# A change to a kernel

A Trainium2 kernel in raw Bass. Each change is traced through the code before it is run; then its result is given, and at the end why.

## The inputs

From the reference program:

~~~python
D_MODEL = 1024
BATCH = 1
SEQ = 512
DEPTH = 2
DEC_BATCH = 8
DEC_SEQ = 8
PAST_LEN = 256
PAGE_SIZE = 128
HEAD_DIM = 64
N_MOBA_HEADS = 4
N_SWA_HEADS = 4
SWA_GROUPS = ((128, 1), (512, 4), (2048, 16))
N_SWA_GROUPS = len(SWA_GROUPS)
N_ATTN_HEADS = N_MOBA_HEADS + N_SWA_GROUPS * N_SWA_HEADS
ATTN_IN = 3 * N_ATTN_HEADS * HEAD_DIM
ATTN_OUT = (N_MOBA_HEADS + N_SWA_HEADS) * HEAD_DIM
MOBA_BLOCK = 256
MOBA_TOPK = 3
Q_BLOCK = 128
ROPE_THETA = 10000.0
GLA_HEADS = 4
GLA_DK = D_MODEL // 2 // GLA_HEADS
GLA_DV = D_MODEL // GLA_HEADS
GLA_RANK = 16
GLA_TAU = 16.0
GLA_CHUNK = 64
GLA_IN = 2 * GLA_HEADS * GLA_DK + 2 * GLA_HEADS * GLA_DV
D_FF = 2816
CONV_W = 3
N_EVEN = (DEPTH + 1) // 2
N_ODD = DEPTH // 2
DN_ALPHA = (2.0 * DEPTH) ** 0.25
DN_BETA = (8.0 * DEPTH) ** -0.25
LN_EPS = 1e-5
RMS_EPS = 1e-6
kernel_name = "moba_dilated_gla_convffn_deepnorm_step"
~~~

The reference program's inputs, by name, type and shape:

~~~text
x_prompt: float32 [1, 512, 1024]
x_sample: float32 [8, 8, 1024]
cache_moba_kv: float32 [1, 20, 128, 2, 4, 64]
state_swa0_kv: float32 [1, 8, 128, 2, 4, 64]
state_swa1_kv: float32 [1, 8, 256, 2, 4, 64]
state_swa2_kv: float32 [1, 8, 256, 2, 4, 64]
state_gla: float32 [1, 8, 4, 128, 256]
state_ffn_conv: float32 [2, 8, 2, 5632]
page_table: int32 [8, 2]
attn_w_in: float32 [1, 1024, 3072]
attn_w_out: float32 [1, 512, 1024]
gla_w_in: float32 [1, 1024, 3072]
gla_w_a1: float32 [1, 1024, 16]
gla_w_a2: float32 [1, 16, 512]
gla_b_a: float32 [1, 512]
gla_norm_g: float32 [1, 256]
gla_w_out: float32 [1, 1024, 1024]
ln_mix_g: float32 [2, 1024]
ln_mix_b: float32 [2, 1024]
ffn_w_up: float32 [2, 1024, 5632]
ffn_conv_w: float32 [2, 3, 5632]
ffn_conv_b: float32 [2, 5632]
ffn_w_down: float32 [2, 2816, 1024]
ln_ffn_g: float32 [2, 1024]
ln_ffn_b: float32 [2, 1024]
~~~

## The kernel

This version passes the check below. Parts that the changes do not touch are left out, as marked.

~~~python
from contextlib import ExitStack
import concourse.bass as bass
from concourse import mybir
F32 = mybir.dt.float32
F32R = mybir.dt.float32r
I32 = mybir.dt.int32
U8 = mybir.dt.uint8
ALU = mybir.AluOpType
ACT = mybir.ActivationFunctionType
AXX = mybir.AxisListType.X
P = 128
D = 1024
KD = D // P
NP = 512
SEQS, T_NEW = 8, 8
NS = SEQS * T_NEW
NT = NP + NS
TILES = [(0, P), (P, P), (2 * P, P), (3 * P, P), (NP, NS)]
NTILE = len(TILES)
PQ = NP // P
HALF = 512
SPLIT = NT // 2
PRE = NP - SPLIT
HD = 64
PAGE = 128
DFF = 2816
NJ = DFF // P
DOWN_GROUPS = [(k0, min(4, NJ - k0)) for k0 in range(0, NJ, 4)]
SIDE = 2 * SEQS + 4
UP_RUNS = [(1, 0), (0, 0), (1, 1), (0, 1)]
TAIL = 2 + 2 * SEQS
ALPHA = (2.0 * 2) ** 0.25
LN_EPS = 1e-5
RMS_EPS = 1e-6
ATT_SCALE = HD ** -0.5
GH, GK, GV = 4, 128, 256
NLEV = 7
TAU = 16.0
LOWEST = -3.0e38
GROUP_PAST = [256, 128, 256, 256]
GROUP_AT = [0, 320, 512, 832]
S_COLS = 1152
CACHE_BLOCK = [0, 2, 3, 5]
NBLK = 7
KEY_BLOCKS = []
# ... lines 46 to 49 left out
UNIT = 2048
UNITS = ([("attn_in", c, NTILE) for c in range(12)] + [("attn_out", c, NTILE) for c in range(2)]
# ... lines 52 to 55 left out
UNIT_NO = {(k, c): n for n, (k, c, _) in enumerate(UNITS)}
STEPS_BEFORE = [sum(s for _, _, s in UNITS[:n]) for n in range(len(UNITS) + 1)]
LOADS = 2
def steps_at(kind, c, t):
    return STEPS_BEFORE[UNIT_NO[(kind, c)]] + t + 1
PAIR = [(0, 0), (0, 1), (1, 0), (0, 2), (1, 1), (0, 3), (1, 2), (0, 4), (1, 3), (1, 4)]
NORM_UNITS = []
for k_, n_ in (("attn_out", 2), ("down0", 2 * len(DOWN_GROUPS)), ("gla_out", 4), ("down1", 2 * len(DOWN_GROUPS))):
    NORM_UNITS.append([UNIT_NO[(k_, c_)] for c_ in range(n_)])
PAIRED = {units_[-2] for units_ in NORM_UNITS}
def freed(n):
    return STEPS_BEFORE[n] + PAIR.index((0, NTILE - 1)) + 1 if n in PAIRED else STEPS_BEFORE[n + 1]
def norm_steps(stage):
    m = len(NORM_UNITS[stage])
    return [(c, t) for c in range(m - 2) for t in range(NTILE)] + [(m - 2 + a, t) for a, t in PAIR]
def norm_sums(stage):
    per_half = len(NORM_UNITS[stage]) // 2
    return [(c // per_half, t) for c, t in norm_steps(stage) if c % per_half == per_half - 1]
def unit_width(n):
    kind, c, _ = UNITS[n]
    if kind in ("down0", "down1"):
        return DOWN_GROUPS[c % len(DOWN_GROUPS)][1] * HALF
    return KD * P if kind == "gla_a1" else UNIT
LEV_WITH_SAMPLE = [l < 3 or l == NLEV for l in range(NLEV + 1)]
LEV_BEFORE = [sum(1 + w for w in LEV_WITH_SAMPLE[:l]) for l in range(NLEV + 2)]
LEV_ALL = LEV_BEFORE[-1]
LEV_FIRST = 6
HEAD_STEPS = PQ + SEQS
def levels_done(m):
    h, l = divmod(m, NLEV + 1)
    return h * LEV_ALL + LEV_BEFORE[l + 1]
def decayed_of(m):
    h, l = divmod(m, NLEV + 1)
    return None if l == NLEV else h * NLEV + l
LEVEL_STEPS = GH * (NLEV + 1)
def pieces_of(t, g):
    return g != 1 or t >= PQ - 1
ROPED = 3
# ... lines 94 to 98 left out
V_STORES = 16 * sum(pieces_of(t_, g_) for t_ in range(NTILE) for g_ in range(4))
class Count:
    def __init__(self, sem):
        self.sem, self.n = sem, 0
    def one(self):
        self.n += 1
        return 1
def build_program(nc, io):
    with ExitStack() as ctx:
        def sb(name, shape, dt=F32):
            return ctx.enter_context(nc.sbuf_tensor(name, shape, dt))
        def sem(name):
            return ctx.enter_context(nc.semaphore(name))
        SBUF_FIRST = 16512
        def at_place(name, shape, first, dt=F32):
            return nc.alloc_sbuf_tensor_at(name, shape, dt, offset=SBUF_FIRST + 4 * first)
        SLOT = NT + NS
# ... lines 116 to 121 left out
        ident = at_place("ident", [P, P], 27648)
# ... lines 123 to 132 left out
        ps = ctx.enter_context(nc.psum_tensor("ps", [P, 8, HALF], F32))
        TURN = (5, 6)
# ... lines 135 to 137 left out
        def cut(region, at, n):
            return region[:, at:at + n]
        gb = cut(arena, 21560, 2 * D).rearrange("p (a c) -> p a c", a=2)
        v_tok = cut(arena, 0, 5120).rearrange("p (t c) -> p t c", t=NTILE)
        qkT = cut(arena, 5120, 16 * NT).rearrange("p (c n) -> p c n", c=16)
        v_cache = v_cache_reg[:, :].rearrange("p (s b c) -> p s b c", s=4, b=NBLK)
        masks = cut(arena, 14336, 1792)
        MASK_AT = [0, 512, 768, 1280]
        s_buf = cut(arena, 16128, 3584).rearrange("p (b c) -> p b c", b=2)
        def score_at(qi, g):
            width = (qi + 1) * P
            return [0, 512, 512 + min(width, 256), 512 + min(width, 256) + width][g]
# ... lines 150 to 159 left out
        srd = small[:, 212:216].rearrange("p (n g) -> p n g", g=2)
# ... lines 161 to 167 left out
        pT = cut(x_reg, 1792, 14 * P).rearrange("p (b c) -> p b c", b=14)
        s_mask = cut(x_reg, 3584, S_COLS)
        kcT = [cut(region, 0, 14 * P).rearrange("p (a c) -> p a c", a=14) for region in (attn_side, attn_side2)]
        o_tok = cut(attn_side, 14 * P, 512)
# ... lines 172 to 203 left out
        g_t1 = cut(arena, 18304, NT)
        def pair_of(at, n):
            return [cut(gla_side, at + i * n, n) for i in range(2)]
        g_qb = pair_of(0, NT)
# ... lines 208 to 229 left out
        turned = sem("turned")
# ... lines 231 to 241 left out
        nm_ready = sem("nm_ready")
        probs = sem("probs")
        pv_done = sem("pv_done")
        o_ready = sem("o_ready")
        qz_ready = sem("qz_ready")
        k_cached = [sem(f"k_cached{i}") for i in range(2)]
        v_cached = sem("v_cached")
        smask_loaded = sem("smask_loaded")
        sc_done = sem("sc_done")
        s_norm = sem("s_norm")
        spv_done = sem("spv_done")
        soT_ready = sem("soT_ready")
        x_again = sem("x_again")
        gb_loaded = sem("gb_loaded")
        z_read = sem("z_read")
        ln_var = sem("ln_var")
        ln_root = sem("ln_root")
        ln_done = sem("ln_done")
        side_loaded = sem("side_loaded")
        pads_zero = sem("pads_zero")
        ext_ready = sem("ext_ready")
# ... lines 263 to 292 left out
        TURNS_X = 2 * NTILE
        TURNS_QK = 4 * NTILE
        P_BLOCKS = [(qi + 1) + min(qi + 1, 2) + 2 * (qi + 1) for qi in range(PQ)]
        P_BATCH = [-(-b // 4) for b in P_BLOCKS]
        UP0 = TURNS_X + TURNS_QK
        K_BATCH = 4
        SP_BATCH = -(-len(KEY_BLOCKS) // 4)
        BATCH_BEFORE_SAMPLE = UP0 + 4 * sum(P_BATCH) + PQ
        BATCH_LN0 = BATCH_BEFORE_SAMPLE + 2 * (4 * K_BATCH + SP_BATCH) + 2
        BATCH_LN1 = BATCH_LN0 + TURNS_X
        BATCH_GLA = BATCH_LN1 + TURNS_X
        BATCH_Y = BATCH_GLA + 2 * GH
        BATCH_LN2 = BATCH_Y + TURNS_X + 2
        BATCH_O = [UP0 + 4 * sum(P_BATCH[:qi + 1]) + qi for qi in range(PQ)]
        LO_BATCHES = ([b for b in range(TURNS_X)] + BATCH_O
                      + [b0 + b for b0 in (BATCH_LN0, BATCH_LN1, BATCH_Y, BATCH_LN2) for b in range(TURNS_X)])
        def keys_turned(s):
            return BATCH_BEFORE_SAMPLE + (s + 1) * K_BATCH + (SP_BATCH if s > 4 else 0)
# ... lines 311 to 328 left out
        def of_unit(w, n, kn):
            return w[:, n % 2, 0:unit_width(n)].rearrange("p (k c) -> p k c", k=kn)
        @block.sync
        def _(sp):
            def load_unit(n):
                if n >= 2:
                    sp.wait_ge(lo_done, n - 1)
                for dst, src in unit_source(n):
                    sp.dma_start(dst, src).then_inc(raw_loaded[n % 2], 16)
            sp.dma_start(x_tok[:, 0:PQ, :], io["x_prompt"][0].rearrange("(t p) c -> p t c", p=P)).then_inc(x_loaded, 16)
            sp.dma_start(x_tok[0:NS, PQ, :], io["x_sample"].rearrange("s t c -> (s t) c")).then_inc(x_loaded, 16)
            load_unit(0)
            load_unit(1)
            sp.dma_start(page_ids[:, :], io["page_table"].rearrange("s (g o) -> o (s g)", o=1)).then_inc(pages_loaded, 16)
            for g in range(3):
                rows = io[f"state_swa{g}_kv"].shape[2]
                sp.dma_start(io[f"swa{g}_s"][0, :, 0:rows - T_NEW].rearrange("s r a h d -> s (r a h d)"),
                             io[f"state_swa{g}_kv"][0, :, T_NEW:rows].rearrange("s r a h d -> s (r a h d)")).then_inc(kv_stored, 16)
            for n in range(2, 14):
                load_unit(n)
# ... lines 349 to 352 left out
                def to(b, n):
                    return k_stage[s % 2][:, b:b + n, :] if what == 0 else v_cache[:, s % 4, b:b + n, :]
# ... lines 355 to 381 left out
            def load_ln(n, which, l):
                for a, v in enumerate((io[f"ln_{which}_g"], io[f"ln_{which}_b"])):
                    sp.dma_start(gb_of[n][:, a, :], v[l:l + 1, :].partition_broadcast(P)
                                 .rearrange("q o c -> q (o c)")).then_inc(gb_loaded, 16)
# ... lines 386 to 401 left out
            def ffn_down(l, extra):
                base = UNIT_NO[(f"down{l}", 0)]
                load_unit(base)
                load_unit(base + 1)
                sp.wait_ge(conv_step, (l + 1) * NJ * 13)
                load_ln(2 * l + 1, "ffn", l)
                for n in range(base + 2, base + 12 + extra):
                    load_unit(n)
            sp.wait_ge(soT_ready, 2)
            load_ln(0, "mix", 0)
            ffn_up(0)
# ... lines 413 to 443 left out
        def _(pe):
            batch = Count(turned)
            def turn(pieces):
                bank = TURN[batch.n % 2]
                if batch.n >= 2:
                    pe.wait_ge(turned_out, batch.n - 1)
                if batch.n - 2 in LO_BATCHES:
                    pe.wait_ge(x_lo, LO_BATCHES.index(batch.n - 2) + 1)
                for col, src in pieces:
                    rows, cols = src.shape
                    last = pe.transpose(ps[0:cols, bank, col:col + rows], src, ident[0:rows, 0:rows])
                last.then_inc(turned, batch.one())
            def turn_x(t):
                r0, n = TILES[t]
                for half in range(2):
                    turn([(j * P, x_tok[0:n, t, (half * 4 + j) * P:(half * 4 + j + 1) * P]) for j in range(4)])
            def unit_here(n):
                pe.wait_ge(lo_done, n + 1)
            def lo_here(stage_batch, n):
                pe.wait_ge(x_lo, LO_BATCHES.index(stage_batch) + n)
            def three_products(out, lhs, rhs, ks, first, last):
                for i in range(ks):
                    for a, b in ((0, 0), (0, 1), (1, 0)):
                        mm = pe.matmul(out, lhs(i, a), rhs(i, b), start=first and i == 0 and a + b == 0,
                                       stop=last and i == ks - 1 and a == 1)
                return mm
            def project(n, t, k0, kn, first, last):
                parts = xTh, xTl
                w = of_unit(w_hi, n, kn), of_unit(w_lo, n, kn)
                three_products(ps[:, t, :], lambda i, a: parts[a][:, k0 + i, t * P:(t + 1) * P],
                               lambda i, b: w[b][:, i, :], kn, first, last).then_inc(steps, 1)
# ... lines 475 to 478 left out
            def turn_rope(r):
                c, t = divmod(r, NTILE)
                n = TILES[t][1]
                pe.wait_ge(roped, r + 1)
                turn([(j * P, roped_buf[0:n, r % 3, j * P:(j + 1) * P]) for j in range(4)])
# ... lines 484 to 492 left out
                        pe.wait_ge(qk_read, (c - 1) * NTILE + t + 1)
                    elif not late:
                        pe.wait_ge(v_read, t + 1)
                    project(n, t, 4 * late, 4, not late, bool(late))
                    r = c * NTILE + t - 2
                    if late == (t >= 2) and 0 <= r < 4 * NTILE:
                        turn_rope(r)
            def head_rows(g, h):
                return slice(HD * (h % 2), HD * (h % 2) + HD), 2 * g + h // 2
            def scores(n):
                qi, h = divmod(n, 4)
                for g in range(4):
                    rows, c = head_rows(g, h)
                    k0 = max(0, qi - 1) * P if g == 1 else 0
                    if n >= 1:
                        pe.wait_ge(s_read, 4 * (n - 1) + g + 1)
                    elif g == 0:
                        pe.wait_ge(turned_out, UP0)
                        pe.wait_ge(qk_read, 4 * NTILE)
                        pe.wait_ge(v_read, 2 * NTILE)
                    pe.matmul(ps[:, g, 0:(qi + 1) * P - k0], qkT[rows, c, qi * P:(qi + 1) * P],
                              qkT[rows, 8 + c, k0:(qi + 1) * P], start=True, stop=True).then_inc(s_ready, 1)
            def prob_blocks(qi):
                out = []
                for g in range(4):
                    k0 = max(0, qi - 1) if g == 1 else 0
                    out += [(score_at(qi, g) + (kt - k0) * P, kt, g) for kt in range(k0, qi + 1)]
                return out
            def values(n):
                qi, h = divmod(n, 4)
                blocks = prob_blocks(qi)
                pe.wait_ge(probs, 2 * n + 2)
                for b0 in range(0, len(blocks), 4):
                    turn([(j * P, s_buf[:, n % 2, col:col + P]) for j, (col, _, _) in enumerate(blocks[b0:b0 + 4])])
                if n >= 2:
                    pe.wait_ge(o_ready, 2 * (n - 1))
                pe.wait_ge(turned_out, batch.n)
                bank = (4, 7)[n % 2]
                for merged in range(2):
                    mine = [i for i, b in enumerate(blocks) if (b[2] > 0) == bool(merged)]
                    for i in mine:
                        _, kt, g = blocks[i]
                        mm = pe.matmul(ps[:, bank, merged * P:merged * P + P], pT[:, i, :],
                                       v_tok[:, kt, (2 * g + h // 2) * P:(2 * g + h // 2 + 1) * P],
                                       start=i == mine[0], stop=i == mine[-1])
                mm.then_inc(pv_done, 1)
            def turn_o(qi):
                pe.wait_ge(o_ready, 8 * (qi + 1))
                turn([(j * P, o_tok[:, j * P:(j + 1) * P]) for j in range(4)])
            scores(0)
            for n in range(16):
                if n + 1 < 16:
                    scores(n + 1)
                values(n)
                if n % 4 == 3:
                    turn_o(n // 4)
            def turn_keys(s):
                pe.wait_ge(k_cached[s % 2], 80 * (s // 2 + 1))
                for b0 in range(0, 14, 4):
                    turn([(j * P, k_stage[s % 2][:, (b0 + j) % NBLK, (b0 + j) // NBLK * P:(b0 + j) // NBLK * P + P])
                          for j in range(min(4, 14 - b0))])
            turn_keys(0)
            pe.wait_ge(qz_ready, 1)
            for tile in range(2):
                for s4 in range(4):
# ... lines 558 to 561 left out
                    if s4 == 0:
                        pe.wait_ge(s_read, 64 + 4 * tile)
                    for g in range(4):
                        rows = slice(32 * s4, 32 * s4 + 32)
                        past = GROUP_PAST[g]
                        for pair in range(2):
                            b = pair * NBLK + CACHE_BLOCK[g]
                            pe.matmul(ps[rows, g, 0:past], qz[:, 2 * g + pair, s].rearrange("p h q -> p (h q)"),
                                      kcT[s % 2][:, b:b + past // P, :].rearrange("p b c -> p (b c)"),
                                      start=pair == 0, stop=pair == 1, tile_position=(0, 32 * s4))
                        for pair in range(2):
                            mm = pe.matmul(ps[rows, g, past:past + NS], qz[:, 2 * g + pair, s].rearrange("p h q -> p (h q)"),
                                           qkT[:, 8 + 2 * g + pair, NP:NT],
                                           start=pair == 0, stop=pair == 1, tile_position=(0, 32 * s4))
                    mm.then_inc(sc_done, 1)
                pe.wait_ge(s_norm, 2 * tile + 2)
                pe.wait_ge(v_cached, 320 * (tile + 1))
                for b0 in range(0, len(KEY_BLOCKS), 4):
                    turn([(j * P, s_buf[:, 0, col:col + kn]) for j, (col, kn, _, _) in enumerate(KEY_BLOCKS[b0:b0 + 4])])
                pe.wait_ge(turned_out, batch.n)
                if tile == 0:
                    pe.wait_ge(o_ready, 32)
                else:
                    pe.wait_ge(soT_ready, 1)
                for merged in range(2):
                    mine = [i for i, b in enumerate(KEY_BLOCKS) if (b[2] > 0) == bool(merged)]
                    mine = [i for i in mine if KEY_BLOCKS[i][3] is None] + [i for i in mine if KEY_BLOCKS[i][3] is not None]
                    for pair in range(2):
                        at = (2 * merged + pair) * P
                        for i in mine:
                            _, kn, g, cb = KEY_BLOCKS[i]
                            if cb is None:
                                mm = pe.matmul(ps[:, 4, at:at + P], v_tok[0:NS, PQ, g * 256 + pair * P:g * 256 + pair * P + P],
                                               pT[0:NS, i, :], start=i == mine[0], stop=False, skip_group_check=True)
                                continue
                            for s4 in range(4):
                                mm = pe.matmul(ps[:, 4, at + 32 * s4:at + 32 * s4 + 32], v_cache[:, s4, cb, pair * P:pair * P + P],
                                               pT[:, i, 32 * s4:32 * s4 + 32], start=False, stop=i == mine[-1],
                                               skip_group_check=True)
                mm.then_inc(spv_done, 1)
            pe.wait_ge(soT_ready, 2)
            lo_here(BATCH_O[PQ - 1], 1)
            def turn_sides(l):
                pe.wait_ge(side_loaded, 48 * (l + 1))
                for v in range(2):
                    turn([(j * SIDE, side[0:SIDE, (v * NJ + j) * P:(v * NJ + j + 1) * P]) for j in range(NJ)])
            def products_before_norm(stage, groups, before_tile=None):
                sums = norm_sums(stage)
                for c, t in norm_steps(stage):
                    n = NORM_UNITS[stage][c]
# ... lines 612 to 622 left out
            def after_ln(stage, tiles):
                for t in tiles:
                    pe.wait_ge(ln_done, stage * NTILE + t + 1)
                    turn_x(t)
            def run_here(m, stage, first_batch):
                if m == 0:
                    after_ln(stage, range(3))
                    lo_here(first_batch, 6)
                elif m == 1:
                    after_ln(stage, [3])
                elif m == 2:
                    after_ln(stage, [4])
                    pe.wait_ge(turned_out, first_batch + TURNS_X)
                    lo_here(first_batch, TURNS_X)
            def ffn(l):
                base = UNIT_NO[(f"up{l}", 0)]
                parts = xTh, xTl
                def up(j, u, first):
                    slot = (base + u) % 2
                    w = [part[:, slot, :].rearrange("p (v k c) -> p v k c", v=2, k=KD) for part in (w_hi, w_lo)]
                    pe.wait_ge(lo_done, j + (base + 1))
                    for m, (v, run) in enumerate(UP_RUNS):
                        if not first:
                            pe.wait_ge(ext_ready, j * 4 + (l * NJ * 4 - 3 + m))
                        else:
                            run_here(m, 2 * l, BATCH_LN2 if l else BATCH_LN0)
                        three_products(ps[:, m, 0:SPLIT], lambda k, a: w[a][:, v, k, :],
                                       lambda k, b: parts[b][:, k, run * SPLIT:(run + 1) * SPLIT], KD, True, True).then_inc(steps, 1)
                def turn_tail(j, u, first):
                    pe.wait_ge(tail_ready, j + (l * NJ + 1))
                    if not first:
                        pe.wait_ge(tail_out, j + (l * NJ - 1))
                    for v in range(2):
                        mm = pe.transpose(ps[0:TAIL, TURN[u], v * P:v * P + P], tl[:, u, v, :], ident[:, :])
                    mm.then_inc(tail_turned, 1)
                up(0, 0, True)
                up(1, 1, False)
# ... lines 660 to 668 left out
                def rows_here(c, t):
                    pe.wait_ge(h_lo, 2 * l * len(DOWN_GROUPS) + c + 1)
                products_before_norm(2 * l + 1, lambda c: [(4 * (c % 2), kn) for _, kn in DOWN_GROUPS], rows_here)
                pe.wait_ge(tail_out, (l + 1) * NJ)
            ffn(0)
            fm = Count(fm_read)
            def fm_banks(i):
                return i % 2, 2 + i % 2
            def feature_major(i, kn, lhs, rhs, done, bias_free=True):
                a, b = fm_banks(i)
                for k in range(kn):
                    pe.matmul(ps[:, a, 0:SPLIT], lhs(k), rhs(k, 0, SPLIT), start=k == 0, stop=k == kn - 1)
                for k in range(kn):
                    mm = pe.matmul(ps[:, b, 0:SPLIT], lhs(k), rhs(k, SPLIT, NT), start=k == 0, stop=k == kn - 1)
                mm.then_inc(done, 1)
            parts = xTh, xTl
            for c in range(GH):
# ... lines 686 to 688 left out
                for run in range(2):
                    for a in range(2):
# ... lines 691 to 695 left out
                        three_products(ps[:, 2 * run + a, 0:SPLIT], lambda k, p: w[p][:, k, a * P:(a + 1) * P],
                                       lambda k, p: parts[p][:, k, run * SPLIT:(run + 1) * SPLIT], KD, True, True).then_inc(steps, 1)
            n = UNIT_NO[("gla_a1", 0)]
            unit_here(n)
# ... lines 700 to 739 left out
            def turn_keys_of(h):
                pe.wait_ge(kz_ready, 3 * h + 1)
                turn([(c * P, g_kb[h % 2][:, c * P:(c + 1) * P]) for c in range(PQ)])
                turn([(0, g_kb[h % 2][:, NP:NT])])
            def state_product(h, i, lhs, rhs):
                n = h * HEAD_STEPS + i
                if n >= 4:
                    pe.wait_ge(gs_read, n - 3)
                pe.matmul(ps[:, n % 4, 0:GV], lhs, rhs, start=True, stop=True).then_inc(gs_done, 1)
            turn_keys_of(0)
            for h in range(GH):
# ... lines 751 to 754 left out
                for c in range(PQ):
# ... lines 756 to 761 left out
                    if c >= 1:
                        pe.wait_ge(gs_read, h * HEAD_STEPS + c)
                        mm = pe.matmul(ps[:, bank, 0:GV], g_qb[par][:, c * P:(c + 1) * P], g_state[(c - 1) % 2],
                                       start=False, stop=True)
                    mm.then_inc(go_done, 1)
                n = h * NTILE + PQ
                pe.wait_ge(go_read, n - 1)
# ... lines 769 to 773 left out
                for s in range(SEQS):
                    mm = pe.matmul(ps[0:NS, bank, 0:GV], g_qz[par][:, s, :], g_sst[par][:, s, :], start=False, stop=s == SEQS - 1)
                mm.then_inc(go_done, 1)
                for s in range(SEQS):
                    if s == 4 and h + 1 < GH:
                        turn_keys_of(h + 1)
                    state_product(h, PQ + s, g_kz[par][0:NS, s, :], vv)
            def turn_y(t):
                r0, n = TILES[t]
                pe.wait_ge(y_ready, t + 1)
                for half in range(2):
                    turn([(j * P, g_r[0:n, t, (half * 4 + j) * P:(half * 4 + j + 1) * P]) for j in range(4)])
# ... lines 786 to 788 left out
            def y_here(c, t):
                if c == 0:
                    if t + 2 < NTILE:
                        turn_y(t + 2)
                    pe.wait_ge(turned_out, BATCH_Y + 2 * t + 2)
                    lo_here(BATCH_Y, 2 * t + 2)
# ... lines 795 to 797 left out
        def _(act):
            batch = Count(turned_out)
            def take(dst, src_view, wait_more=None):
                act.wait_ge(turned, batch.n + 1)
                act.activation(dst, src_view(ps[:, TURN[batch.n % 2], :]), ACT.Copy).then_inc(turned_out, batch.one())
            def take_x(t):
                r0, n = TILES[t]
                for half in range(2):
                    take(xTh[:, half * 4:half * 4 + 4, r0:r0 + n],
                         lambda b: b.rearrange("p (j c) -> p j c", j=4)[:, :, 0:n])
            def split_hi(n):
                act.wait_ge(raw_loaded[n % 2], 16 * LOADS * (n // 2 + 1))
                if n >= 2:
                    act.wait_ge(steps, freed(n - 2))
                a = unit_width(n)
                act.activation(w_hi[:, n % 2, 0:a], raw[:, n % 2, 0:a], ACT.Copy).then_inc(hi_done, 1)
# ... lines 814 to 816 left out
            for n in range(12):
# ... lines 818 to 820 left out
                for t in range(NTILE):
                    if c >= 4 and late:
                        rows = TILES[t][1]
                        act.wait_ge(steps, steps_at("attn_in", n, t))
                        act.activation(v_tok[0:rows, t, (c - 4) * HALF:(c - 3) * HALF], ps[0:rows, t, :], ACT.Copy).then_inc(v_read, 1)
                    r = c * NTILE + t - 2
                    if late == (t >= 2) and 0 <= r < 4 * NTILE:
# ... lines 828 to 831 left out
            def exps(n):
                qi = n // 4
                width = (qi + 1) * P
                sbuf = s_buf[:, n % 2]
                act.wait_ge(nm_ready, n + 1)
                act.activation(sbuf[:, 0:width], sbuf[:, 0:width], ACT.Exp, bias=nm[:, n, 0:1], scale=ATT_SCALE,
                               accum_out=den[:, n, 0:1]).then_inc(probs, 1)
                end = score_at(qi, 3) + width
                act.activation(sbuf[:, 512:end], sbuf[:, 512:end], ACT.Exp, bias=nm[:, n, 1:2], scale=ATT_SCALE,
                               accum_out=den[:, n, 1:2]).then_inc(probs, 1)
            def take_probs(n):
                nblk = P_BLOCKS[n // 4]
                if n >= 1:
                    act.wait_ge(pv_done, n)
                for b0 in range(0, nblk, 4):
                    k = min(4, nblk - b0)
                    take(pT[:, b0:b0 + k, :], lambda b: b.rearrange("p (j c) -> p j c", j=4)[:, 0:k, :])
            exps(0)
            for n in range(16):
                if n + 1 < 16:
                    exps(n + 1)
                take_probs(n)
                if n % 4 == 3:
                    qi = n // 4
                    take(xTh[:, 0:4, qi * P:(qi + 1) * P], lambda b: b.rearrange("p (j c) -> p j c", j=4))
            def take_keys(s):
                if s >= 2:
                    act.wait_ge(sc_done, s - 1)
                for b0 in range(0, 14, 4):
                    k = min(4, 14 - b0)
                    take(kcT[s % 2][:, b0:b0 + k, :], lambda b: b.rearrange("p (j c) -> p j c", j=4)[:, 0:k, :])
            take_keys(0)
            for tile in range(2):
                for s4 in range(4):
                    if 4 * tile + s4 + 1 < SEQS:
                        take_keys(4 * tile + s4 + 1)
                act.wait_ge(nm_ready, 17 + tile)
                for merged, (a, b) in enumerate(((0, 320), (320, S_COLS))):
                    act.activation(s_buf[:, 0, a:b], s_buf[:, 0, a:b], ACT.Exp, bias=snm[:, tile, merged:merged + 1],
                                   scale=ATT_SCALE, accum_out=sden[:, tile, merged:merged + 1]).then_inc(probs, 1)
                act.wait_ge(pv_done, 16)
                if tile:
                    act.wait_ge(spv_done, tile)
                for b0 in range(0, len(KEY_BLOCKS), 4):
                    blocks = KEY_BLOCKS[b0:b0 + 4]
                    full = [b[1] for b in blocks]
                    act.wait_ge(turned, batch.n + 1)
                    bank = TURN[batch.n % 2]
                    for j, kn in enumerate(full):
# ... lines 881 to 899 left out
            def take_sides():
                for v in range(2):
                    take(feat[:, v, :, :].rearrange("p j r -> p (j r)"), lambda b: b[:, 0:NJ * SIDE])
# ... lines 903 to 925 left out
                def silu(j, u):
                    act.wait_ge(conv_step, j * 13 + (l * NJ * 13 + 6))
                    act.activation(conv_y[:, u, 1, :], conv_y[:, u, 1, :], ACT.Silu).then_inc(silu_done, 1)
                def take_tail(j, u):
                    act.wait_ge(tail_turned, j + (l * NJ + 1))
                    dst = side[0:TAIL, :].rearrange("r (v c) -> r v c", v=2)[:, :, bass.ds(j * P, P)]
                    act.activation(dst, ps[0:TAIL, TURN[u], 0:2 * P].rearrange("r (v c) -> r v c", v=2), ACT.Copy).then_inc(tail_out, 1)
# ... lines 933 to 947 left out
                def h_split(c):
                    k0, kn = DOWN_GROUPS[c % groups]
                    act.wait_ge(conv_step, (l * NJ + k0 + kn) * 13)
                    act.wait_ge(steps, STEPS_BEFORE[max(first_unit, first_unit + c - 1)])
                    act.activation(xTh[:, 4 * (c % 2):4 * (c % 2) + kn, 0:NT], hT[:, k0:k0 + kn, :], ACT.Copy).then_inc(h_hi, 1)
# ... lines 953 to 960 left out
            def copy_fm(i, dst, scale=1.0, func=ACT.Copy, bias=None):
                for bank, a, b in ((i % 2, 0, SPLIT), (2 + i % 2, SPLIT, NT)):
                    if bias is None:
                        ins = act.activation(dst[:, a:b], ps[:, bank, 0:b - a], func, scale=scale)
                    else:
                        ins = act.activation(dst[:, a:b], ps[:, bank, 0:b - a], ACT.Identity, bias=bias)
                ins.then_inc(fm_read, 1)
# ... lines 968 to 989 left out
            def decay(m):
                g = decayed_of(m) if m < LEVEL_STEPS else None
                if g is not None:
                    act.wait_ge(lev_diff, g + 1)
                    e = lev_e[:, g % 2, 0:NT if g % NLEV < 3 else NP]
                    act.activation(e, e, ACT.Exp, scale=1.0 / TAU).then_inc(lev_exp, 1)
# ... lines 996 to 1011 left out
            def decays_of(h):
                if h == 0:
                    act.wait_ge(lev_ready, GH * NLEV)
                elif h >= 2:
                    act.wait_ge(gs_read, (h - 1) * HEAD_STEPS)
                act.activation(from_start[h % 2], g_b[:, h], ACT.Exp, scale=1.0 / TAU).then_inc(decays, 1)
                act.wait_ge(end_diff, h + 1)
                act.activation(to_end, to_end, ACT.Exp, scale=1.0 / TAU).then_inc(decays, 1)
            def take_keys_of(h):
                if h >= 2:
                    act.wait_ge(gs_done, (h - 1) * HEAD_STEPS)
                take(g_kt[h % 2][:, 0:PQ, :], lambda b: b.rearrange("p (j c) -> p j c", j=4))
                take(g_kt[h % 2][0:NS, PQ, :], lambda b: b[0:NS, 0:P])
# ... lines 1025 to 1052 left out
        def _(dve):
            vs = Count(vec)
            def settle():
                dve.wait_ge(vec, vs.n)
            dve.memset(eps_ln[:, 0:1], LN_EPS)
            dve.memset(eps_ln[:, 1:2], RMS_EPS).then_inc(vec, vs.one())
            def split_lo(n):
                dve.wait_ge(hi_done, n + 1)
                a = unit_width(n)
                dve.tensor_tensor(w_lo[:, n % 2, 0:a], raw[:, n % 2, 0:a], w_hi[:, n % 2, 0:a].bitcast(F32),
                                  ALU.subtract).then_inc(lo_done, 1)
            def batch_lo(b, k0, r0, n):
                dve.wait_ge(turned_out, b + 1)
                dve.tensor_tensor(xTl[:, k0:k0 + 4, r0:r0 + n],
                                  ps[:, TURN[b % 2], :].rearrange("p (j c) -> p j c", j=4)[:, :, 0:n],
                                  xTh[:, k0:k0 + 4, r0:r0 + n].bitcast(F32), ALU.subtract).then_inc(x_lo, 1)
            def x_los(first_batch, t):
                for half in range(2):
                    batch_lo(first_batch + 2 * t + half, 4 * half, *TILES[t])
# ... lines 1072 to 1075 left out
            for r in range(4 * NTILE):
# ... lines 1077 to 1094 left out
                if r >= 3:
                    dve.wait_ge(turned, TURNS_X + r - 2)
                if r - 3 >= 2 * NTILE:
                    dve.wait_ge(k_stored[r % ROPED], K_STORES[r - 3])
# ... lines 1099 to 1101 left out
            def soft_scores(n):
                qi, h = divmod(n, 4)
                if n >= 2:
                    dve.wait_ge(pv_done, n - 1)
                else:
                    dve.wait_ge(turned, UP0)
                    for i in range(ROPED):
                        dve.wait_ge(k_stored[i], stores_[i])
                for g in range(4):
                    full = 256 if g == 1 else 512
                    width = min((qi + 1) * P, full)
                    dve.wait_ge(s_ready, 4 * n + g + 1)
                    acc = mb[:, n, 0:1] if g == 0 else mx[:, n, g:g + 1]
                    dve.tensor_tensor_reduce(s_buf[:, n % 2, score_at(qi, g):score_at(qi, g) + width], ps[:, g, 0:width],
                                             masks[:, MASK_AT[g] + full - width:MASK_AT[g] + full],
                                             1.0, LOWEST, ALU.add, ALU.max, acc).then_inc(s_read, 1)
                dve.wait_ge(s_read, 4 * n + 4)
                dve.tensor_reduce(mb[:, n, 1:2], mx[:, n, 1:4], AXX, ALU.max).then_inc(vec, vs.one())
                settle()
                dve.tensor_scalar(nm[:, n, :], mb[:, n, :], -ATT_SCALE, None, ALU.mult).then_inc(nm_ready, 1)
            def outputs(n):
                qi, h = divmod(n, 4)
                dve.wait_ge(probs, 2 * n + 2)
                dve.reciprocal(rden[:, n, :], den[:, n, :]).then_inc(vec, vs.one())
                settle()
                dve.wait_ge(pv_done, n + 1)
                if h == 0 and qi >= 1:
                    dve.wait_ge(turned, UP0 + 4 * sum(P_BATCH[:qi]) + qi)
                for merged in range(2):
                    at = merged * 256 + h * HD
                    own = merged * P + h % 2 * HD
                    dve.tensor_scalar(o_tok[:, at:at + HD], ps[:, (4, 7)[n % 2], own:own + HD],
                                      rden[:, n, merged:merged + 1], None, ALU.mult).then_inc(o_ready, 1)
            soft_scores(0)
            for n in range(16):
                if n + 1 < 16:
                    soft_scores(n + 1)
                if n % 4 == 0 and n:
                    batch_lo(BATCH_O[n // 4 - 1], 0, (n // 4 - 1) * P, P)
                outputs(n)
            batch_lo(BATCH_O[PQ - 1], 0, (PQ - 1) * P, P)
            for tile in range(2):
                dve.wait_ge(sc_done, 4 * tile + 4)
                dve.wait_ge(smask_loaded, 16 * (tile + 1))
                if tile == 0:
                    dve.wait_ge(pv_done, 16)
                else:
                    dve.wait_ge(turned, BATCH_BEFORE_SAMPLE + 5 * K_BATCH + SP_BATCH)
                for g in range(4):
                    a, width = GROUP_AT[g], GROUP_PAST[g] + NS
                    acc = smb[:, tile, 0:1] if g == 0 else smx[:, tile, g:g + 1]
                    dve.tensor_tensor_reduce(s_buf[:, 0, a:a + width], ps[:, g, 0:width], s_mask[:, a:a + width],
                                             1.0, LOWEST, ALU.add, ALU.max, acc).then_inc(s_read, 1)
                dve.wait_ge(s_read, 64 + 4 * (tile + 1))
                dve.tensor_reduce(smb[:, tile, 1:2], smx[:, tile, 1:4], AXX, ALU.max).then_inc(vec, vs.one())
                settle()
                dve.tensor_scalar(snm[:, tile, :], smb[:, tile, :], -ATT_SCALE, None, ALU.mult).then_inc(nm_ready, 1)
                dve.wait_ge(probs, 32 + 2 * (tile + 1))
                dve.reciprocal(srd[:, tile, :], sden[:, tile, :]).then_inc(vec, vs.one())
                settle()
                for merged, (a, b) in enumerate(((0, 320), (320, S_COLS))):
                    dve.tensor_scalar(s_buf[:, 0, a:b], s_buf[:, 0, a:b], srd[:, tile, merged:merged + 1], None,
                                      ALU.mult).then_inc(s_norm, 1)
                dve.wait_ge(spv_done, tile + 1)
                for part in range(2):
                    for merged in range(2):
                        for pair in range(2):
                            for b in range(2):
                                src = (ps[HD * b:HD * b + HD, 4, (2 * merged + pair) * P:(2 * merged + pair + 1) * P]
                                       .rearrange("p (s h q) -> p s h q", s=4, h=4)[:, :, 2 * pair + b, :])
                                t0 = NP + 32 * tile
                                hi, lo = [x[HD * b:HD * b + HD, 2 * merged + pair, t0:t0 + 32].rearrange("p (s q) -> p s q", s=4)
                                          for x in (xTh, xTl)]
                                ins = (dve.tensor_tensor(lo, src, hi.bitcast(F32), ALU.subtract) if part
                                       else dve.tensor_copy(hi, src))
                    if part == 0:
                        ins.then_inc(vec, vs.one())
                        settle()
                ins.then_inc(soT_ready, 1)
            split_lo(12)
            def residual(stage, half, t, step, count):
                n = TILES[t][1]
                dve.wait_ge(steps, step)
                z = x_tok[0:n, t, half * HALF:(half + 1) * HALF]
                dve.scalar_tensor_tensor(z, z, ALPHA, ps[0:n, t, :], ALU.mult, ALU.add).then_inc(z_read, 1)
                dve.wait_ge(z_read, count)
                dve.bn_stats(ln_stats[0:n, t, half, :], z).then_inc(vec, vs.one())
            def normalise(stage, t):
                n = TILES[t][1]
                settle()
                dve.bn_aggr(ln_mv[0:n, t, :], ln_stats[0:n, t, :, :]).then_inc(ln_var, 1)
                dve.wait_ge(ln_var, stage * NTILE + t + 1)
                x = x_tok[0:n, t, :]
                dve.scalar_tensor_tensor(x, x, ln_mv[0:n, t, 0:1], gb_of[stage][0:n, 0, :], ALU.subtract, ALU.mult).then_inc(vec, vs.one())
                dve.wait_ge(ln_root, stage * NTILE + t + 1)
                dve.reciprocal(ln_sd[0:n, t, 1:2], ln_sd[0:n, t, 0:1]).then_inc(vec, vs.one())
                settle()
                dve.scalar_tensor_tensor(x, x, ln_sd[0:n, t, 1:2], gb_of[stage][0:n, 1, :], ALU.mult, ALU.add).then_inc(ln_done, 1)
            def residual_ln(stage, duty, first_batch):
                dve.wait_ge(gb_loaded, 32 * (stage + 1))
# ... lines 1202 to 1221 left out
            def units_of(kind, n):
                return [UNIT_NO[(kind, c)] for c in range(n)]
            def down_norm(l, first_batch):
                groups = len(DOWN_GROUPS)
                units = units_of(f"down{l}", 2 * groups)
                def h_split(c):
                    kn = DOWN_GROUPS[c % groups][1]
                    k0 = DOWN_GROUPS[c % groups][0]
                    at = 4 * (c % 2)
                    dve.wait_ge(h_hi, 2 * l * groups + c + 1)
                    dve.tensor_tensor(xTl[:, at:at + kn, 0:NT], hT[:, k0:k0 + kn, :],
                                      xTh[:, at:at + kn, 0:NT].bitcast(F32), ALU.subtract).then_inc(h_lo, 1)
                def duty(c):
                    split_lo(units[c] + 1)
                    h_split(c + 1)
                h_split(0)
                residual_ln(2 * l + 1, duty, first_batch)
            def conv(j, u, l, first):
# ... lines 1240 to 1244 left out
                for v in (1, 0):
                    at = 0 if v else 6
                    dve.wait_ge(ext_ready, j * 4 + (l * NJ * 4 + (3 if v else 4)))
                    for tap in range(3):
                        if tap:
                            dve.wait_ge(conv_step, base + (at + 2 * tap))
                        w = fj[:, u, v, 2 * SEQS + tap:2 * SEQS + tap + 1]
                        yp, ys = conv_y[:, u, v, 0:NP], conv_y[:, u, v, NP:NT].rearrange("p (s t) -> p s t", s=SEQS)
# ... lines 1253 to 1269 left out
            def ffn(l):
                conv(0, 0, l, True)
                conv(1, 1, l, True)
                with dve.Fori(1, NJ // 2) as i:
                    conv(i * 2, 0, l, False)
                    conv(i * 2 + 1, 1, l, False)
# ... lines 1276 to 1296 left out
            def blocks(x, ncol, half):
                return x[:, 0:ncol].rearrange("p (n a c) -> p n a c", a=2, c=half)
# ... lines 1299 to 1376 left out
            def prepare_samples(h):
                par = h % 2
                if h >= 2:
                    dve.wait_ge(gs_done, (h - 1) * HEAD_STEPS)
                dve.wait_ge(turned_out, BATCH_GLA + 2 * h + 2)
                dve.tensor_tensor(g_kz[par][0:NS, :, :], g_kt[par][0:NS, PQ:PQ + 1, :].to_broadcast([NS, SEQS, P]),
                                  seq_of_row.rearrange("p (s o) -> p s o", o=1).to_broadcast([NS, SEQS, P]), ALU.mult).then_inc(kz_ready, 1)
            def gate_out(h, t):
                n = h * NTILE + t
                rows = TILES[t][1]
                dve.wait_ge(sq_done, n + 1)
                r = g_r[0:rows, t, h * GV:(h + 1) * GV]
                dve.tensor_tensor(r, ps[0:rows, (4, 7)[n % 2], 0:GV], r, ALU.mult).then_inc(go_read, 1)
# ... lines 1390 to 1450 left out
            def zero_pads():
                for x in (xTh, xTl):
                    pool.memset(x[:, :, NT:SLOT].bitcast(F32), 0.0).then_inc(pad_zero, 1)
# ... lines 1454 to 1460 left out
            def store_piece(src, t, g, a, done):
                if not pieces_of(t, g):
                    return
                name, at = new_rows[g]
                if t < PQ:
                    r0 = 0 if g == 1 else t * P
                    dst = io[f"{name}_p"][0, 0, r0:r0 + P, a].rearrange("r h d -> r (h d)")
                elif g == 0:
                    dst = io["moba_s"][0, :, :, a].rearrange("s r h d -> s r (h d)")
                else:
                    dst = io[f"{name}_s"][0, :, at:at + T_NEW, a].rearrange("s r h d -> s r (h d)")
                pool.dma_start(dst, src).then_inc(done, 16)
# ... lines 1473 to 1490 left out
            def ffn(l):
                pool.memset(ext[:, :, :, 0:2], 0.0).then_inc(pads_zero, 1)
                pool.wait_ge(tail_out, (l + 1) * NJ)
                pool.dma_start(io["ffn_p"][l, 0], side[0:2, :]).then_inc(tail_stored, 16)
                pool.dma_start(io["ffn_s"][l].rearrange("s r c -> (s r) c"), side[2:TAIL, :]).then_inc(tail_stored, 16)
# ... lines 1496 to 1532 left out
_INS = ["x_prompt", "x_sample", "cache_moba_kv", "state_swa0_kv", "state_swa1_kv", "state_swa2_kv", "state_gla",
# ... lines 1534 to 1536 left out
_OUTS = [("y_prompt", (1, 512, 1024)), ("y_sample", (8, 8, 1024)),
# ... lines 1538 to 1557 left out
    groups = [causal, window[:, 2 * P:], causal & ((i - past) % 4 == 0), causal & ((i - past) % 16 == 0)]
# ... lines 1559 to 1561 left out
    s4, q = row // 32, row % T_NEW
# ... lines 1563 to 1585 left out
def kernel(**inputs):
# ... lines 1587 to 1592 left out
    for name, a in list(given.items()) + list(shape_constants().items()):
        arrays[f"in_{name}"] = a
        io[name] = nc.dram_tensor(f"in_{name}", a.shape, mybir.dt.from_np(a.dtype), kind="ExternalInput").ap()
    for name, shape in _OUTS:
        io[name] = nc.dram_tensor(f"out_{name}", shape, F32, kind="ExternalOutput").ap()
# ... lines 1598 to 1601 left out
~~~

## The check

Each version is built for the chip and then run in the instruction-level simulator with its race detector on. The run must end, and the outputs must be finite and agree with the reference within bounds. A version can fail by a data race, a semaphore race, a deadlock, NaN or inf, wrong values, a read of memory that it has not written, or a refusal by the build. The simulator fills memory that was never written with NaN and refuses most reads of bytes that still belong to an earlier tile.

## Change 1, to the kernel above

~~~diff
--- before.py
+++ after.py
@@ -248,8 +248,9 @@
         v_cached = sem("v_cached")
         smask_loaded = sem("smask_loaded")
         sc_done = sem("sc_done")
-        s_norm = sem("s_norm")
+        so_scaled = sem("so_scaled")
         spv_done = sem("spv_done")
+        so_turned = sem("so_turned")
         soT_ready = sem("soT_ready")
         x_again = sem("x_again")
         gb_loaded = sem("gb_loaded")
@@ -499,9 +500,9 @@
                         turn_rope(r)
             def head_rows(g, h):
                 return slice(HD * (h % 2), HD * (h % 2) + HD), 2 * g + h // 2
-            def scores(n):
+            def scores(n, groups=range(4)):
                 qi, h = divmod(n, 4)
-                for g in range(4):
+                for g in groups:
                     rows, c = head_rows(g, h)
                     k0 = max(0, qi - 1) * P if g == 1 else 0
                     if n >= 1:
@@ -522,8 +523,11 @@
                 qi, h = divmod(n, 4)
                 blocks = prob_blocks(qi)
                 pe.wait_ge(probs, 2 * n + 2)
-                for b0 in range(0, len(blocks), 4):
-                    turn([(j * P, s_buf[:, n % 2, col:col + P]) for j, (col, _, _) in enumerate(blocks[b0:b0 + 4])])
+                for g in range(4):
+                    if g < P_BATCH[qi]:
+                        turn([(j * P, s_buf[:, n % 2, col:col + P]) for j, (col, _, _) in enumerate(blocks[4 * g:4 * g + 4])])
+                    if n + 1 < 16:
+                        scores(n + 1, [g])
                 if n >= 2:
                     pe.wait_ge(o_ready, 2 * (n - 1))
                 pe.wait_ge(turned_out, batch.n)
@@ -541,8 +545,6 @@
                 turn([(j * P, o_tok[:, j * P:(j + 1) * P]) for j in range(4)])
             scores(0)
             for n in range(16):
-                if n + 1 < 16:
-                    scores(n + 1)
                 values(n)
                 if n % 4 == 3:
                     turn_o(n // 4)
@@ -574,7 +576,7 @@
                                            qkT[:, 8 + 2 * g + pair, NP:NT],
                                            start=pair == 0, stop=pair == 1, tile_position=(0, 32 * s4))
                     mm.then_inc(sc_done, 1)
-                pe.wait_ge(s_norm, 2 * tile + 2)
+                pe.wait_ge(probs, 32 + 2 * tile + 2)
                 pe.wait_ge(v_cached, 320 * (tile + 1))
                 for b0 in range(0, len(KEY_BLOCKS), 4):
                     turn([(j * P, s_buf[:, 0, col:col + kn]) for j, (col, kn, _, _) in enumerate(KEY_BLOCKS[b0:b0 + 4])])
@@ -582,23 +584,28 @@
                 if tile == 0:
                     pe.wait_ge(o_ready, 32)
                 else:
-                    pe.wait_ge(soT_ready, 1)
+                    pe.wait_ge(so_scaled, 2)
                 for merged in range(2):
                     mine = [i for i, b in enumerate(KEY_BLOCKS) if (b[2] > 0) == bool(merged)]
                     mine = [i for i in mine if KEY_BLOCKS[i][3] is None] + [i for i in mine if KEY_BLOCKS[i][3] is not None]
-                    for pair in range(2):
-                        at = (2 * merged + pair) * P
-                        for i in mine:
-                            _, kn, g, cb = KEY_BLOCKS[i]
-                            if cb is None:
-                                mm = pe.matmul(ps[:, 4, at:at + P], v_tok[0:NS, PQ, g * 256 + pair * P:g * 256 + pair * P + P],
-                                               pT[0:NS, i, :], start=i == mine[0], stop=False, skip_group_check=True)
-                                continue
-                            for s4 in range(4):
-                                mm = pe.matmul(ps[:, 4, at + 32 * s4:at + 32 * s4 + 32], v_cache[:, s4, cb, pair * P:pair * P + P],
-                                               pT[:, i, 32 * s4:32 * s4 + 32], start=False, stop=i == mine[-1],
-                                               skip_group_check=True)
+                    cols = slice(256 * merged, 256 * merged + 256)
+                    for i in mine:
+                        _, kn, g, cb = KEY_BLOCKS[i]
+                        if cb is None:
+                            mm = pe.matmul(ps[:, 4, cols], pT[0:NS, i, :], v_tok[0:NS, PQ, g * 256:g * 256 + 256],
+                                           start=i == mine[0], stop=False, skip_group_check=True)
+                            continue
+                        for s4 in range(4):
+                            rows = slice(32 * s4, 32 * s4 + 32)
+                            mm = pe.matmul(ps[rows, 4, cols], pT[:, i, rows], v_cache[:, s4, cb, :], start=False,
+                                           stop=i == mine[-1], skip_group_check=True, tile_position=(0, 32 * s4))
                 mm.then_inc(spv_done, 1)
+                if tile == 1:
+                    pe.wait_ge(soT_ready, 1)
+                pe.wait_ge(so_scaled, 2 * tile + 2)
+                for j in range(4):
+                    mm = pe.transpose(ps[:, 7, j * P:(j + 1) * P], o_tok[:, j * P:(j + 1) * P], ident[:, :])
+                mm.then_inc(so_turned, 1)
             pe.wait_ge(soT_ready, 2)
             lo_here(BATCH_O[PQ - 1], 1)
             def turn_sides(l):
@@ -848,9 +855,9 @@
                     take(pT[:, b0:b0 + k, :], lambda b: b.rearrange("p (j c) -> p j c", j=4)[:, 0:k, :])
             exps(0)
             for n in range(16):
+                take_probs(n)
                 if n + 1 < 16:
                     exps(n + 1)
-                take_probs(n)
                 if n % 4 == 3:
                     qi = n // 4
                     take(xTh[:, 0:4, qi * P:(qi + 1) * P], lambda b: b.rearrange("p (j c) -> p j c", j=4))
@@ -1134,10 +1141,10 @@
                                       rden[:, n, merged:merged + 1], None, ALU.mult).then_inc(o_ready, 1)
             soft_scores(0)
             for n in range(16):
+                if n % 4 == 0 and n:
+                    batch_lo(BATCH_O[n // 4 - 1], 0, (n // 4 - 1) * P, P)
                 if n + 1 < 16:
                     soft_scores(n + 1)
-                if n % 4 == 0 and n:
-                    batch_lo(BATCH_O[n // 4 - 1], 0, (n // 4 - 1) * P, P)
                 outputs(n)
             batch_lo(BATCH_O[PQ - 1], 0, (PQ - 1) * P, P)
             for tile in range(2):
@@ -1159,15 +1166,19 @@
                 dve.wait_ge(probs, 32 + 2 * (tile + 1))
                 dve.reciprocal(srd[:, tile, :], sden[:, tile, :]).then_inc(vec, vs.one())
                 settle()
-                for merged, (a, b) in enumerate(((0, 320), (320, S_COLS))):
-                    dve.tensor_scalar(s_buf[:, 0, a:b], s_buf[:, 0, a:b], srd[:, tile, merged:merged + 1], None,
-                                      ALU.mult).then_inc(s_norm, 1)
                 dve.wait_ge(spv_done, tile + 1)
+                if tile == 0:
+                    dve.wait_ge(turned, BATCH_O[PQ - 1] + 1)
+                for merged in range(2):
+                    cols = slice(256 * merged, 256 * merged + 256)
+                    dve.tensor_scalar(o_tok[:, cols], ps[:, 4, cols], srd[:, tile, merged:merged + 1], None,
+                                      ALU.mult).then_inc(so_scaled, 1)
+                dve.wait_ge(so_turned, tile + 1)
                 for part in range(2):
                     for merged in range(2):
                         for pair in range(2):
                             for b in range(2):
-                                src = (ps[HD * b:HD * b + HD, 4, (2 * merged + pair) * P:(2 * merged + pair + 1) * P]
+                                src = (ps[HD * b:HD * b + HD, 7, (2 * merged + pair) * P:(2 * merged + pair + 1) * P]
                                        .rearrange("p (s h q) -> p s h q", s=4, h=4)[:, :, 2 * pair + b, :])
                                 t0 = NP + 32 * tile
                                 hi, lo = [x[HD * b:HD * b + HD, 2 * merged + pair, t0:t0 + 32].rearrange("p (s q) -> p s q", s=4)
~~~

### Trace

1. The hunks, in order.
 - Semaphores: `s_norm` goes, `so_scaled` and `so_turned` come.
 - PE `scores(n, groups=range(4))`: issued group by group, banks 0 to 3.
 - PE `values`: each turn (banks 5, 6) alternates with `scores(n + 1, [g])`; the call ahead of `values(n)` goes.
 - PE sample: the wait on `s_norm` becomes `probs`, 32 + 2·tile + 2.
 - PE sample: the value products swap operands, bank 4; `soT_ready` 1 becomes `so_scaled` 2 in front; four transposes of `o_tok` into bank 7.
 - ACT: `take_probs(n)` before `exps(n + 1)`.
 - DVE: `batch_lo(BATCH_O[..])` before `soft_scores(n + 1)`.
 - DVE sample: scaling of `s_buf` removed; bank 4 is scaled into `o_tok`; the copies into `xTh`/`xTl` read bank 7.

2. Coverage of the interleaved turns. `P_BLOCKS` is 4, 8, 11, 14 for qi = 0 to 3, so `P_BATCH` is 1, 2, 3, 4. `if g < P_BATCH[qi]` with g in 0 to 3 issues each batch once, and slice `4 * g` matches the old b0. Batch numbering, `BATCH_O` and `UP0` stay right.

3. Does the first trip run? PE issues scores(0) in all groups; DVE runs `soft_scores(0)` and raises `nm_ready` to 1; ACT `exps(0)` brings `probs` to 2. PE values(0) passes `probs` 2, turns batch UP0, then issues scores(1) with waits `s_read` 1, 2, 3, 4, all met by soft_scores(0). ACT `take_probs(0)` has no `pv_done` wait and answers the turn. DVE `soft_scores(1)` gets its scores and does not wait on `pv_done`. PE finishes values(0), `pv_done` 1; ACT `exps(1)` passes `nm_ready` 2. The trip completes.

4. A middle trip, n = 4, with two batches. turn_o(0) is batch b = `BATCH_O[0]`; values(4) turns b+1, issues scores(5,[0]), then turns b+2, which needs `x_lo` for b because `batch.n - 2 in LO_BATCHES`. Could DVE be stuck in soft_scores(5), which needs groups issued behind that turn? In the new order `batch_lo(BATCH_O[0], ...)` stands ahead of soft_scores(5). It needs `turned_out` b+1, given by ACT's take after exps(4). exps(4) needs `nm_ready` 5 from soft_scores(4), which DVE runs in trip 3, before outputs(3), and whose scores were issued inside values(3). turn_o(0) needs `o_ready` 8 from outputs(3). No cycle, so b+2 is released. Trips 8 and 12 have the same form with three and four batches.

5. ACT order against PE. In values(12), four turns need `turned_out` from take_probs(12), which waits only on `pv_done` 12, from values(11). exps(13) stands behind take_probs(12) and needs soft_scores(13), whose scores follow those turns. With exps first, PE and ACT would wait on each other; the new order avoids that. Last trip: n = 15 issues no scores(16) and no exps(16), then turn_o(3) waits `o_ready` 32.

6. Buffers in that loop. soft_scores(n+1) writes `s_buf[:, (n+1) % 2]` after `pv_done` n, so the turns of values(n-1) have read it; those turns themselves followed exps(n-1). `pT` is rewritten after `pv_done` n. Score bank g is overwritten by scores(n+1) after `s_read` 4n + g + 1. Banks 4 and 7 wait for `o_ready` 2(n-1). All keep their guards.

7. Sample, read of `s_buf`. Formerly DVE normalised `s_buf` and raised `s_norm`. Now PE waits `probs` 34, then 36. ACT has raised `probs` 32 times in the prompt and raises it twice per tile, each on an exp, so 34 covers both column ranges. DVE rewrites `s_buf[:, 0]` for tile 1 after `turned` ≥ BATCH_BEFORE_SAMPLE + 5·4 + SP_BATCH, past the turns of tile 0. Part of ACT's copy into `pT` is left out; the printed waits on `spv_done` and `pv_done` stay.

8. Shapes of the new products. For a new-key block, the stationary operand `pT[0:NS, i, :]` is 64 by 128 and the moving one, `v_tok[0:NS, PQ, g * 256:g * 256 + 256]`, 64 by 256: output 128 by 256 in bank 4. For a cache block, `pT[:, i, rows]` is 128 by 32 and `v_cache[:, s4, cb, :]` is 128 by 256: output rows 32·s4 to 32·s4+31, with `tile_position=(0, 32 * s4)` matching the output's start partition. The scores already use this position form.

9. Can the second `start` spoil the first half? `start=i == mine[0]` for merged 1 clears the written bits of the whole bank in all four quadrants, as the Trainium skill's PSUM page states, but not the data. All merged 0 products are issued before it, and the TensorE page says matmuls start and complete in program order. Columns 0 to 255 keep finished sums. Within each half the first product covers all 128 partitions and 256 columns, so the tiled products with `start=False` add onto set bits.

10. Layout. Row r of bank 4 is (s4, h, q), 32 rows per sequence; column 256·merged + 128·pair + 64·b + d is the value of head 2·pair + b. `srd[:, tile, merged:merged + 1]` holds one reciprocal per row, so scaling after the sum equals scaling the probabilities. Transposing block j = 2·merged + pair puts 64·b + d on partitions and r on columns. The DVE view `"p (s h q) -> p s h q"` picks h = 2·pair + b from rows HD·b. Only the matching head is kept, so the surplus heads do no harm.

11. `o_tok` under its new use. Tile 0 writes it after `turned` ≥ `BATCH_O[PQ - 1] + 1`, the completion of turn_o(3). Tile 1 writes after `so_turned` 1, waited on by DVE in tile 0. PE reads after `so_scaled` 2, then 4. All 128 rows and 512 columns are written first. It sits at 1792 to 2303 of `attn_side`; `kcT[0]` ends at 1791. Whether another view overlaps in the declarations left out is not visible.

12. Bank 4 and bank 7. Tile 0 products wait `o_ready` 32, after which neither bank has a prompt reader. Is bank 4 free for tile 1 although `soT_ready` 1 was dropped there? Its readers are now the two scalings, and `so_scaled` 2 covers both. Bank 7 is rewritten in tile 1 after `pe.wait_ge(soT_ready, 1)`, raised by the last of the DVE reads. At the end `soT_ready` 2 is still awaited before PE moves on.

13. Is there a cycle across the handshakes? PE raises `spv_done` 1, DVE scales to `so_scaled` 2, PE transposes to `so_turned` 1, DVE copies to `soT_ready` 1. DVE enters tile 1 only then, and PE's key turns there depend on ACT and the loads. Tile 1 repeats with 2, 4, 2, 2. The four transposes do not use `Count(turned)`, so later batch constants hold.

14. Engine legality and same-engine order. `tensor_scalar` takes one PSUM input and writes SBUF, as `outputs` does; `settle()` follows the reciprocal. The transposes take the same operands as turn_o, into a 512-column bank. The `hi`/`lo` pairs keep the `settle()` between parts.

15. Weighing: no fault is found on the printed lines. The riskiest new access is the reuse of `o_tok` and bank 7 by the sample path; `dve.wait_ge(turned, BATCH_O[PQ - 1] + 1)`, `so_turned` and `pe.wait_ge(soT_ready, 1)` close it. The riskiest order, trip 4, is closed by the moved `batch_lo`. An unseen overlap of `attn_side` is the residue. The forecast is that the version passes.

Verdict before the run: it passes the check (chance of passing: 84 in 100).

### Result

The version passed the check.

## Why change 1 passed

A near version deadlocked:

~~~text
DeadlockException: Deadlock detected!
simulate(): machine quiescent with 40 timeline(s) still parked — deadlock:
  core 0 I-10938: parked on SemWait { wait: SyncWait { sync_type: semaphore, id: 139, ant_name: Some("soT_ready"), wait_mode: sem_ge_imm, wait_value: Some(2), wait_reg: None }, receive_overhead_ns: 8 }
  core 0 I-1947: parked on SemWait { wait: SyncWait { sync_type: semaphore, id: 109, ant_name: Some("x_lo"), wait_mode: sem_ge_imm, wait_value: Some(11), wait_reg: None }, receive_overhead_ns: 29 }
[cut]
~~~

From that version to this one:

~~~diff
--- before.py
+++ after.py
@@ -1142,8 +1142,8 @@
             soft_scores(0)
             for n in range(16):
+                if n % 4 == 0 and n:
+                    batch_lo(BATCH_O[n // 4 - 1], 0, (n // 4 - 1) * P, P)
                 if n + 1 < 16:
                     soft_scores(n + 1)
-                if n % 4 == 0 and n:
-                    batch_lo(BATCH_O[n // 4 - 1], 0, (n // 4 - 1) * P, P)
                 outputs(n)
             batch_lo(BATCH_O[PQ - 1], 0, (PQ - 1) * P, P)
~~~

The tightest place is trip n = 4. `turn_o(0)` is batch `BATCH_O[0]`, 30 + 4 = 34 with `UP0` = 30. `values(4)` now turns batch 35, issues `scores(5, [0])`, turns batch 36 and only then issues group 1. Batch 36 reuses batch 34's bank, so `batch.n - 2 in LO_BATCHES` makes PE wait for `x_lo` at index 10 + 1 = 11, the increment of `batch_lo(BATCH_O[0], ...)`. DVE must therefore reach that call before it needs group 1 of scores(5).

In this version `batch_lo` stands ahead of `soft_scores(n + 1)`. It needs only `turned_out` 35, which ACT gives after exps(4), and exps(4) depends on scores issued in values(3).

In the near version DVE entered soft_scores(5) first and needed `s_ready` 4·5 + 2 = 22, issued behind batch 36. The message shows I-1947 parked on `x_lo` 11, exactly that wait and likely PE. I-10938, on `soT_ready` 2, is likely GpSimd, a consequence. The rule is the code's in-order queues with these waits; the message confirms it.

ACT's matching line is `take_probs(n)` ahead of `exps(n + 1)`; the opposite order there is not run.

The trace in hindsight. The forecast was right. Step 4 decided it: it named batch b+2, its `x_lo` wait and the moved `batch_lo`, and the near version's message shows that wait.

Step 5 is false where it says take_probs(12) "waits only on `pv_done` 12": each `take` in it also does `act.wait_ge(turned, batch.n + 1)`. The conclusion stands, since PE's first two turns there do not depend on exps(13).

Steps 7, 8 and 11 rested partly on left-out lines. The pass settles for the simulator the open doubt of step 11 about an overlap in `attn_side`; nothing on a chip follows from it.

To carry over. When score products are interleaved with turns on PE, check for each turn which DVE or ACT call its bank wait needs, and that this call is not queued behind one that needs scores issued after that turn.
